# A change to a kernel

A Trainium2 kernel in Tile. Each change is traced through the code before it is run; then its result is given, and at the end why.

## The inputs

From the reference program:

~~~python
D_MODEL = 1024
BATCH = 1
SEQ = 512
DEPTH = 1
CTX_LEN = 256
GRID_W = 64
N_MOD = 6
EPS = 1e-6
LRU_WIDTH = 1024
LRU_BLOCKS = 8
LRU_BLOCK = LRU_WIDTH // LRU_BLOCKS
CONV_WIDTH = 4
CONV_LEFT = 2
LRU_C = 8.0
HG_HEADS = 8
HG_DK = 128
HG_DV = 128
HG_QK_WIDTH = HG_HEADS * HG_DK
HG_V_WIDTH = HG_HEADS * HG_DV
HG_CHUNK = 64
N_EXPERTS = 32
TOP_K = 4
D_FF = 1024
SWIGLU_LIMIT = 7.0
SWIGLU_ALPHA = 1.702
MOE_BLOCK = 128
IN_SIZES = (LRU_WIDTH, LRU_WIDTH, HG_QK_WIDTH, HG_QK_WIDTH, HG_QK_WIDTH, HG_V_WIDTH, HG_V_WIDTH, D_MODEL, D_MODEL)
IN_COLS = sum(IN_SIZES)
kernel_name = "hybrid_rglru_hgrn2_moe_dit_block"
_first_inputs = setup_inputs
_narrow_inputs = setup_inputs
~~~

The reference program's inputs, by name, type and shape:

~~~text
x: float32 [1, 512, 1024]
c: float32 [1, 1024]
ctx: float32 [1, 256, 1024]
c_ctx: float32 [1024]
ada_w: float32 [1, 1024, 6144]
ada_b: float32 [1, 6144]
norm1_g: float32 [1, 1024]
norm2_g: float32 [1, 1024]
w_in: float32 [1, 1024, 9216]
lru_conv_w: float32 [1, 4, 1024]
lru_conv_b: float32 [1, 1024]
lru_wa: float32 [1, 2, 8, 128, 128]
lru_ba: float32 [1, 2, 8, 128]
lru_wx: float32 [1, 2, 8, 128, 128]
lru_bx: float32 [1, 2, 8, 128]
lru_lam: float32 [1, 2, 1024]
hg_lb_logits: float32 [2, 1024]
hg_norm_g: float32 [1, 128]
w_branch_a: float32 [1, 1024, 1024]
w_branch_b: float32 [1, 1024, 1024]
w_out: float32 [1, 1024, 1024]
router_w: float32 [1, 1024, 32]
router_b: float32 [1, 32]
moe_w1: float32 [1, 32, 1024, 2048]
moe_b1: float32 [1, 32, 2048]
moe_w2: float32 [1, 32, 1024, 1024]
moe_b2: float32 [1, 32, 1024]
final_g: float32 [1024]
~~~

## The kernel

This version passes the check below. Parts that the changes do not touch are left out, as marked.

~~~python
from contextlib import ExitStack
import concourse.bass as bass
import concourse.tile as tile
from concourse import mybir
from concourse.masks import make_identity
F32 = mybir.dt.float32
F32R = mybir.dt.float32r
BF16 = mybir.dt.bfloat16
I32 = mybir.dt.int32
U8 = mybir.dt.uint8
AF = mybir.ActivationFunctionType
OP = mybir.AluOpType
AX = mybir.AxisListType
PSUM = bass.MemoryType.PSUM
P = 128
D = 1024
KT = D // P
T = 512
TT = T // P
C = 256
CT = C // P
H = 8
E = 32
EPS = 1e-6
GELU_C = 0.7978845608028654
TRASH = 4 * T
def body(ctx, tc, a, out, dbg):
    nc = tc.nc
    V, S, G, PE = nc.vector, nc.scalar, nc.gpsimd, nc.tensor
    def pool(stack, name, bufs=1, **kw):
        return stack.enter_context(tc.tile_pool(name=name, bufs=bufs, reuse_waits="tile", **kw))
    cst = pool(ctx, "cst")
    ident = cst.tile([P, P], F32, name="ident")
    make_identity(nc, ident)
    ones = cst.tile([P, P], F32, name="ones")
    V.memset(ones, 1.0)
    epsc = cst.tile([P, 1], F32, name="epsc")
    V.memset(epsc, EPS)
    vecT = cst.tile([P, P], F32, name="vecT")
    sT = cst.tile([P, KT, 2], F32, name="sT")
    mod01 = cst.tile([P, 2, KT, 2], F32, name="mod01")
    scA = cst.tile([P, KT, 2], F32, name="scA")
    ngh = cst.tile([P, 1], F32, name="ngh")
    lbT = cst.tile([P, H], F32, name="lbT")
    omT = cst.tile([P, H], F32, name="omT")
    c2T = cst.tile([P, H], F32, name="c2T")
    lp = cst.tile([P, 16], F32, name="lp")
    ln = cst.tile([P, 16], F32, name="ln")
    bah = cst.tile([P, 32], F32, name="bah")
    def newton_rstd(st, r, var, n):
        q = st.tile([P, n], F32, name="nr_q", bufs=2)
        S.activation(q, var, AF.Sqrt)
        V.reciprocal(r, q)
        V.tensor_mul(q, r, r)
        V.tensor_mul(q, q, var)
        V.tensor_scalar(q, q, -0.5, 1.5, op0=OP.mult, op1=OP.add)
        V.tensor_mul(r, r, q)
# ... lines 58 to 62 left out
    def bank(p=None, name="aux"):
        return (p or psB).tile([P, 512], F32, name=name)
    ybp = pool(yst, "ybp")
    yb = ybp.tile([P, KT, T], F32, name="yb")
    hst = ExitStack()
    hp = pool(hst, "hp", side="right")
    hT = [hp.tile([P, KT, T], F32R, name=f"hT{i}") for i in range(2)]
    hcT = [hp.tile([P, KT, C], F32R, name=f"hcT{i}") for i in range(2)]
    mrow = {}
    with ExitStack() as st:
        s1 = pool(st, "s1")
        vec = s1.tile([P, P], F32, name="vec")
# ... lines 75 to 86 left out
        abias = s1.tile([1, 2 * D], F32, name="abias")
        S.dma_start(abias, a["ada_b"][:, 0:2 * D])
        xt = [s1.tile([P, D], F32, name=f"xt{t}") for t in range(TT + CT)]
# ... lines 90 to 93 left out
        for half in range(2):
            for k in range(KT):
                aw[half, k] = s1.tile([P, 2, 512], F32, name="aw", bufs=8)
# ... lines 97 to 103 left out
        th = s1.tile([P, 16], F32, name="th16")
# ... lines 105 to 109 left out
        e2 = s1.tile([P, 2, H], F32, name="e2")
        lg = vecT[:, 112:128].rearrange("p (l g) -> p l g", l=2)
        mx = s1.tile([P, H], F32, name="mx")
# ... lines 113 to 120 left out
        z = s1.tile([P, 16], F32, name="z16")
        ss = s1.tile([P, 16], F32, name="ss16")
        lam = vecT[:, 64:80]
        S.activation(z, lam, AF.Abs)
        S.activation(z, z, AF.Exp, scale=-1.0 / 64)
        for _ in range(6):
# ... lines 127 to 137 left out
        V.scalar_tensor_tensor(lp, lp, 2.0, z, op0=OP.mult, op1=OP.add)
        V.tensor_scalar_mul(lp, lp, 4.0)
        V.tensor_scalar_mul(ln, lp, -1.0)
        ssq = s1.tile([P, TT + CT], F32, name="ssq")
        rst = s1.tile([P, TT + CT], F32, name="rst")
        junk = s1.tile([P, D], F32, name="junk")
        xT = s1.tile([P, KT, T], F32, name="xT")
        cT = s1.tile([P, KT, C], F32, name="cT")
# ... lines 146 to 160 left out
        for half in range(2):
# ... lines 162 to 171 left out
            mr = s1.tile([P, 256], F32, name="mr", bufs=2)
# ... lines 173 to 185 left out
            for s, (src, dst, n) in enumerate(((xT, hT, T), (cT, hcT, C))):
                for k in range(half * 4, half * 4 + 4):
                    A_, B_ = scA[:, k, s:s + 1], mod01[:, 0, k, s:s + 1]
# ... lines 189 to 197 left out
    def wpiece(src, shape=None, dst=None, bufs=4):
        raw = wp.tile([P, 512], F32, name="w_raw", bufs=4)
        nc.sync.dma_start(raw if shape is None else raw.rearrange("p (s c) -> p s c", s=shape), src)
        hi = (dst or wp).tile([P, 512], F32R, name="w_hi", bufs=bufs)
        lo = (dst or wp).tile([P, 512], F32R, name="w_lo", bufs=bufs)
        S.copy(hi, raw)
        V.tensor_sub(lo, raw, hi.bitcast(F32))
        return hi, lo
    def mm3(acc, l, r, first, last):
        for i, (x, y) in enumerate(((l[0], r[0]), (l[0], r[1]), (l[1], r[0]))):
            PE.matmul(acc, x, y, start=first and i == 0, stop=last and i == 2)
    w_in = a["w_in"][0].rearrange("r (s c) -> r s c", c=D)
    def project(cols, act, n=4, ctx_cols=0, tform=False, shape=None):
        accs = [bank(psA, "acc") for _ in range(n)]
        caccs = [bank() for _ in range(CT)] if ctx_cols else []
        for k in range(KT):
            w = wpiece(cols(k), shape)
            f, l = k == 0, k == KT - 1
            for c in range(n):
                cs = slice(c * P, (c + 1) * P)
                if tform:
                    mm3(accs[c], [h[:, k, cs] for h in act], w, f, l)
                else:
                    mm3(accs[c], [x[:, cs] for x in w], [h[:, k, :] for h in act], f, l)
            for c in range(len(caccs)):
                mm3(caccs[c], [h[:, k, c * P:(c + 1) * P] for h in hcT], w, f, l)
        return accs, caccs
    def win(s, c0):
        return lambda k: w_in[k * P:(k + 1) * P, s, c0:c0 + 512]
    with ExitStack() as st:
        hg = pool(st, "hg")
        v = hg.tile([P, TT, D], F32, name="v")
        vc = hg.tile([P, CT, D], F32, name="vc")
        bm = [hg.tile([P, T], F32, name=f"bm{d}") for d in range(2)]
        tri = [hg.tile([P, P], U8, name=f"tri{d}") for d in range(2)]
        trn = [hg.tile([P, P], F32, name=f"trn{d}") for d in range(2)]
        sb = [[hg.tile([P, T], F32, name=f"sb{d}{i}") for i in range(2)] for d in range(2)]
        lbb = hg.tile([P, D], F32, name="lbb")
        c2b = hg.tile([P, D], F32, name="c2b")
        with ExitStack() as s2:
            lt = pool(s2, "lt")
            for d in range(2):
                V.memset(bm[d], 1.0)
                V.memset(bm[d].rearrange("p (b c) -> p b c", c=P)[:, :, (0, P - 1)[d]:(0, P - 1)[d] + 1], 0.0)
                tf = lt.tile([P, P], F32, name="tf")
                G.affine_select(out=tf, in_=ones, pattern=[[(1, -1)[d], P]], base=0,
                                channel_multiplier=(-1, 1)[d], compare_op=OP.is_ge, fill=0.0)
                V.tensor_copy(tri[d], tf)
                G.affine_select(out=trn[d], in_=ones, pattern=[[(-1, 1)[d], P]], base=0,
                                channel_multiplier=(1, -1)[d], compare_op=OP.is_gt, fill=0.0)
                for i in range(2):
                    V.memset(sb[d][i], 0.0)
            l2 = lt.tile([P, 2, D], F32, name="l2")
            nc.gpsimd.dma_start(l2, a["hg_lb_logits"][None, :, :].to_broadcast([P, 2, D]))
            mxb = lt.tile([P, D], F32, name="mxb")
            V.tensor_max(mxb, l2[:, 0], l2[:, 1])
            V.tensor_sub(l2, l2, mxb[:, None, :].to_broadcast([P, 2, D]))
            S.activation(l2, l2, AF.Exp)
            V.tensor_add(mxb, l2[:, 0], l2[:, 1])
# ... lines 257 to 259 left out
        with ExitStack() as s2:
            l3 = pool(s2, "l3")
            ab = l3.tile([1, 4 * D], F32, name="ab")
            S.dma_start(ab, a["ada_b"][:, 2 * D:])
            for i in range(2):
                pm = bank(psA, "acc")
                for k in range(KT):
                    w = l3.tile([P, 2 * D], F32, name="aw2", bufs=2)
                    S.dma_start(w, a["ada_w"][0, k * P:(k + 1) * P, (2 + 2 * i) * D:(4 + 2 * i) * D])
                    for j in range(4):
                        o_ = pm[32 * j:32 * j + 1, :]
                        if k == 0:
                            PE.matmul(o_, ones[0:1, 0:1], ab[:, i * 2 * D + j * 512:][:, :512], start=True, stop=False,
                                      tile_position=(0, 32 * j))
                        PE.matmul(o_, sT[:, k, 0:1], w[:, j * 512:(j + 1) * 512], start=False, stop=k == KT - 1,
                                  tile_position=(0, 32 * j))
                mrow[i] = cst.tile([P, 512], F32, name=f"mrow{i}")
                for j in range(4):
                    (S.copy if j % 2 else V.tensor_copy)(mrow[i][32 * j:32 * j + 1, :], pm[32 * j:32 * j + 1, :])
        hw = pool(st, "hw", 2)
        for half in range(2):
            cs = slice(half * 512, half * 512 + 512)
            accs, caccs = project(win(5, half * 512), hT, ctx_cols=512, tform=True)
            for t in range(TT):
                (S.copy if t % 2 else V.tensor_copy)(v[:, t, cs], accs[t])
            for t in range(CT):
                (S.copy if t % 2 else V.tensor_copy)(vc[:, t, cs], caccs[t])
        sbi = [0, 0]
        reach = (((0, 64), (32, 64), (64, 128), (96, 128)), ((0, 32), (0, 64), (64, 96), (64, 128)))
        def head(p, hh, u, k, q2, sg, S0):
            h = 2 * p + hh
            o = bank(name="aux")
            hcols = slice(h * P, (h + 1) * P)
            first = True
            for d in range(2):
                c = 2 * d + hh
                rv = slice(None, None, -1) if d else slice(None)
                lf, kh, qh = u[:, c, :], k[:, c, :], q2[:, hh, :]
                gb = hw.tile([P, T], F32, name="gb")
                V.tensor_tensor_scan(gb[:, rv], bm[d][:, rv], lf[:, rv], 0.0, op0=OP.mult, op1=OP.add)
                g8 = gb.rearrange("p (c t) -> p c t", t=64)
                g4 = gb.rearrange("p (b t) -> p b t", t=P)
                mid, bnd, end = (31, 63, 127) if d == 0 else (32, 64, 0)
                f0, f1 = (0, 1) if d == 0 else (1, 0)
                Bt = hw.tile([P, T], F32, name="Bt")
                At = hw.tile([P, T], F32, name="At")
                Ot = hw.tile([P, TT, 2, 64], F32, name="Ot")
                Kt = hw.tile([P, T], F32, name="Kt")
                Gt = hw.tile([P, T], F32, name="Gt")
                eg = hw.tile([P, TT], F32, name="eg")
                b8 = lambda t: t.rearrange("p (c t) -> p c t", t=64)
                b4 = lambda t: t.rearrange("p (b t) -> p b t", t=P)
                V.tensor_sub(b8(Bt), g8, g8[:, :, mid:mid + 1].to_broadcast([P, 8, 64]))
                S.activation(At, Bt, AF.Exp)
                S.activation(Bt, Bt, AF.Exp, scale=-1.0)
                V.scalar_tensor_tensor(At, At, 0.5, qh, op0=OP.mult, op1=OP.mult)
                V.tensor_mul(Bt, Bt, kh)
                o4 = Ot.rearrange("p b c t -> p b (c t)")
                V.tensor_sub(o4, g4, g4[:, :, bnd:bnd + 1].to_broadcast([P, TT, P]))
                S.activation(Ot[:, :, f0, :], Ot[:, :, f0, :], AF.Exp, scale=-1.0)
                S.activation(Ot[:, :, f1, :], Ot[:, :, f1, :], AF.Exp)
                q4, k4 = (x.rearrange("p (b c t) -> p b c t", c=2, t=64) for x in (qh, kh))
                V.tensor_mul(Ot[:, :, f0, :], Ot[:, :, f0, :], k4[:, :, f0, :])
                V.scalar_tensor_tensor(Ot[:, :, f1, :], Ot[:, :, f1, :], 0.5, q4[:, :, f1, :], op0=OP.mult, op1=OP.mult)
                V.tensor_sub(b4(Kt), g4[:, :, end:end + 1].to_broadcast([P, TT, P]), g4)
                S.activation(Kt, Kt, AF.Exp)
                V.tensor_mul(Kt, Kt, kh)
# ... lines 327 to 330 left out
                for b in range(TT):
                    c0 = b * P
                    for j in range(4):
                        s0 = slice(c0 + 32 * j, c0 + 32 * j + 32)
                        t0, t1 = reach[d][j]
                        PE.matmul(sc[32 * j:32 * j + 32, c0 + t0:c0 + t1], Bt[:, s0], At[:, c0 + t0:c0 + t1],
                                  start=True, stop=True, tile_position=(0, 32 * j))
                    PE.matmul(sc[64 * f0:64 * f0 + 64, c0 + 64 * f1:c0 + 64 * f1 + 64], Ot[:, b, f0, :], Ot[:, b, f1, :],
# ... lines 339 to 353 left out
                kt = hw.tile([P, 3 * P], F32, name="kt")
# ... lines 355 to 359 left out
                for i, b in enumerate(order):
# ... lines 361 to 364 left out
                    if i < 3:
                        sn = hw.tile([P, P], F32, name="sn", bufs=4)
                        V.scalar_tensor_tensor(sn, st_, eg[:, b:b + 1], up[:, i * P:(i + 1) * P], op0=OP.mult, op1=OP.add)
                        st_ = sn
            sq = hw.tile([P, T], F32, name="sq")
# ... lines 370 to 376 left out
            if "o" in dbg:
                od = hw.tile([P, T], F32, name="od")
                V.tensor_copy(od, o)
                nc.sync.dma_start(dbg["o"][:, h, :], od)
        for p in range(H // 2):
            accs, caccs = project(lambda k: w_in[k * P:(k + 1) * P, 3:5, p * 256:p * 256 + 256], hT, ctx_cols=512, shape=2)
            u = hg.tile([P, 4, T], F32, name="u")
            kk = hg.tile([P, 4, T], F32, name="kk")
# ... lines 385 to 392 left out
            uc = hg.tile([P, CT, 512], F32, name="uc")
            kc = hg.tile([P, CT, 512], F32, name="kc")
# ... lines 395 to 420 left out
            S0 = hg.tile([P, 4, P], F32, name="S0")
# ... lines 422 to 425 left out
            q2 = hg.tile([P, 2, T], F32, name="q2")
            sg = hg.tile([P, 2, T], F32, name="sg")
# ... lines 428 to 436 left out
    ya = yap.tile([P, KT, T], F32, name="ya")
    mp = pool(yst, "mp")
    thm = [mp.tile([P, KT, T], F32, name=f"thm{i}") for i in range(2)]
    with ExitStack() as st:
        rg = pool(st, "rg")
        W = C + T
        us = []
        for half in range(2):
            accs, caccs = project(win(0, half * 512), hT, ctx_cols=512)
            axc = rg.tile([P, CT, 512], F32, name="axc")
            for t in range(CT):
                (S.copy if t % 2 else V.tensor_copy)(axc[:, t, :], caccs[t])
            for c in range(4):
# ... lines 450 to 453 left out
                u = rg.tile([P, W], F32, name="ru", bufs=8)
# ... lines 455 to 463 left out
        def lru(g):
            u = us[g]
            wg = rg.tile([P, 2, 2, P], F32, name="wg", bufs=2)
            for i, n in enumerate(("lru_wa", "lru_wx")):
                nc.sync.dma_start(wg[:, i], a[n][0, :, g].rearrange("d i j -> i d j"))
            rt = rg.tile([P, 2, W], F32, name="rt")
            it = rg.tile([P, 2, W], F32, name="it")
            mt = rg.tile([P, 2, W], F32, name="mt")
            for d in range(2):
# ... lines 473 to 485 left out
                a2 = rg.tile([P, W], F32, name="a2")
# ... lines 487 to 489 left out
            hs = rg.tile([P, 2, W], F32, name="hs")
# ... lines 491 to 499 left out
            V.tensor_add(ya[:, g, :], hs[:, 0, C:], hs[:, 1, C:])
        def merge_gate(i, half):
            accs, _ = project(win(7 + i, half * 512), hT)
            for c in range(4):
                S.activation(thm[i][:, half * 4 + c, :], accs[c], AF.Tanh, scale=0.5)
        def branch_gate(half):
            accs, _ = project(win(1, half * 512), hT)
            for c in range(4):
                g = half * 4 + c
                x = accs[c]
                t1 = rg.tile([P, T], F32, name="ge1", bufs=2)
                S.activation(t1, x, AF.Square)
                V.tensor_scalar(t1, t1, GELU_C * 0.044715, GELU_C, op0=OP.mult, op1=OP.add)
                V.tensor_mul(t1, t1, x)
                S.activation(t1, t1, AF.Tanh)
                V.scalar_tensor_tensor(t1, t1, 1.0, x, op0=OP.add, op1=OP.mult)
                V.scalar_tensor_tensor(ya[:, g, :], t1, 0.5, ya[:, g, :], op0=OP.mult, op1=OP.mult)
# ... lines 517 to 526 left out
    mg = [op_.tile([P, KT, T], F32R, name=f"mg{i}") for i in range(2)]
    with ExitStack() as st:
        bp = pool(st, "bp")
        yz = []
        for i, y in enumerate((yb, ya)):
            hi = bp.tile([P, KT, T], F32R, name=f"yh{i}")
            lo = bp.tile([P, KT, T], F32R, name=f"yl{i}")
            for k in range(KT):
                S.copy(hi[:, k, :], y[:, k, :])
                V.tensor_sub(lo[:, k, :], y[:, k, :], hi[:, k, :].bitcast(F32))
            yz.append((hi, lo))
        for half in range(2):
            for i, (w, th) in enumerate((("w_branch_b", thm[1]), ("w_branch_a", thm[0]))):
                accs, _ = project(lambda k: a[w][0, k * P:(k + 1) * P, half * 512:half * 512 + 512], yz[i])
                for c in range(4):
                    j = half * 4 + c
                    V.scalar_tensor_tensor(th[:, j, :], th[:, j, :], 1.0, accs[c], op0=OP.add, op1=OP.mult)
                    if i:
                        V.tensor_add(th[:, j, :], th[:, j, :], thm[1][:, j, :])
                        S.copy(mg[0][:, j, :], th[:, j, :])
                        V.tensor_sub(mg[1][:, j, :], th[:, j, :], mg[0][:, j, :].bitcast(F32))
    if "mg" in dbg:
        nc.sync.dma_start(dbg["mg"], thm[0])
    yst.close()
    mo = pool(ctx, "mo")
    base = mo.tile([P, TT, D], F32, name="base")
    hp3 = [mo.tile([P, TT, D], BF16, name=f"hp{i}") for i in range(3)]
    m5b = mo.tile([P, D], F32, name="m5b")
    L = mo.tile([P, TT, E], F32, name="L")
    Gd = mo.tile([P, TT, E], F32, name="Gd")
    info = mo.tile([P, TT, E, 6], BF16, name="info")
    pos = mo.tile([P, TT, E], F32, name="pos")
    cnt = mo.tile([1, E], I32, name="cnt")
    b1p = mo.tile([96, 2 * D], BF16, name="b1p")
    sel = mo.tile([96, E], BF16, name="sel")
    acc = tc.dram_tile([TRASH + P, 256], F32, name="acc")
    def split3(dst, src, tmp):
        for i in range(3):
            S.copy(dst[i], src)
            if i < 2:
                V.tensor_sub(tmp, src, dst[i])
                src = tmp
    V.memset(sel, 0.0)
    for i in range(3):
        G.affine_select(out=sel[32 * i:32 * i + 32, :], in_=ones[32 * i:32 * i + 32, :E], pattern=[[-1, E]], base=0,
                        channel_multiplier=1, compare_op=OP.is_equal, fill=0.0)
    with ExitStack() as st:
        wk = pool(st, "b1")
        b1t = wk.tile([E, 2 * D], F32, name="b1t", bufs=1)
        b1u = wk.tile([E, 2 * D], F32, name="b1u", bufs=1)
        S.dma_start(b1t, a["moe_b1"][0])
        split3([b1p[32 * i:32 * i + 32, :] for i in range(3)], b1t, b1u)
    with ExitStack() as st:
        wo = pool(st, "wo")
        wk = pool(st, "wk", 2)
        zt = wk.tile([P, 256], F32, name="zt", bufs=1)
        V.memset(zt, 0.0)
        G.dma_start(acc.rearrange("(p a) c -> p a c", p=P), zt[:, None, :].to_broadcast([P, (TRASH + P) // P, 256]))
        for t in range(TT):
            nc.sync.dma_start(base[:, t, :], a["x"][0, t * P:(t + 1) * P, :])
        m2b = wk.tile([P, D], F32, name="m2b", bufs=1)
        m3b = wk.tile([P, D], F32, name="m3b", bufs=1)
        m4b = wk.tile([P, D], F32, name="m4b", bufs=1)
        n2b = wk.tile([P, D], F32, name="hr", bufs=1)
        S.dma_start(n2b, a["norm2_g"].to_broadcast([P, D]))
        for i, dst in enumerate((m2b, m3b, m4b, m5b)):
            for hf in range(2):
                j = 2 * (i % 2) + hf
                G.partition_broadcast(dst[:, hf * 512:(hf + 1) * 512], mrow[i // 2][32 * j:32 * j + 1, :], channels=P)
        V.tensor_scalar_mul(m2b, m2b, 0.5)
        V.scalar_tensor_tensor(m4b, m4b, 1.0, n2b, op0=OP.add, op1=OP.mult)
        rw = wk.tile([P, KT, E], F32, name="rw", bufs=1)
        S.dma_start(rw, a["router_w"][0].rearrange("(k p) e -> p k e", p=P))
        rb = wk.tile([P, E], F32, name="rb", bufs=1)
        S.dma_start(rb, a["router_b"].to_broadcast([P, E]))
        io32 = wk.tile([P, E], F32, name="io32", bufs=1)
        G.iota(io32, [[1, E]], base=0, channel_multiplier=0, allow_small_or_imprecise_dtypes=True)
        pid4 = wk.tile([P, 1], F32, name="pid4", bufs=1)
        G.iota(pid4, [[0, 1]], base=0, channel_multiplier=4, allow_small_or_imprecise_dtypes=True)
        onesb = wk.tile([P, P], BF16, name="onesb", bufs=1)
        V.memset(onesb, 1.0)
        before = wk.tile([P, P], BF16, name="before", bufs=1)
        G.affine_select(out=before, in_=onesb, pattern=[[1, P]], base=0, channel_multiplier=-1,
                        compare_op=OP.is_gt, fill=0.0)
        wos = [[wpiece(a["w_out"][0, k * P:(k + 1) * P, hf * 512:(hf + 1) * 512],
                       **({} if k < 2 else {"dst": wo, "bufs": 2 * KT - 4})) for hf in range(2)] for k in range(KT)]
        v8 = wk.tile([P, TT, 8], F32, name="v8", bufs=1)
        i8 = wk.tile([P, TT, 8], mybir.dt.uint32, name="i8", bufs=1)
        for t in range(TT):
            ts_ = slice(t * P, (t + 1) * P)
            for hf in range(2):
# ... lines 618 to 621 left out
                tmp = wk.tile([P, 512], F32, name="otmp")
                V.tensor_mul(tmp, po, m2b[:, hs_])
                V.tensor_add(base[:, t, hs_], base[:, t, hs_], tmp)
            sq = wk.tile([P, D], F32, name="hn")
            var = wk.tile([P, 1], F32, name="var")
            r = wk.tile([P, 1], F32, name="rs")
# ... lines 628 to 632 left out
            if "h2" in dbg:
                nc.sync.dma_start(dbg["h2"][ts_, :], sq)
                nc.sync.dma_start(dbg["x1"][ts_, :], base[:, t, :])
            h2T = wk.tile([P, KT, P], F32, name="h2T", bufs=1)
            for hf in range(2):
                pt = bank()
                for k in range(4):
                    PE.transpose(pt[:, k * P:(k + 1) * P], sq[:, hf * 512 + k * P:hf * 512 + (k + 1) * P], ident)
                (S.copy if hf else V.tensor_copy)(h2T[:, hf * 4:hf * 4 + 4, :].rearrange("p k t -> p (k t)"), pt)
            pl = bank()
            for k in range(KT):
                PE.matmul(pl[:, :E], h2T[:, k, :], rw[:, k, :], start=k == 0, stop=k == KT - 1)
            V.tensor_add(L[:, t, :], pl[:, :E], rb)
            V.max(v8[:, t, :], L[:, t, :])
            V.max_index(i8[:, t, :], v8[:, t, :], L[:, t, :])
            split3([h[:, t, :] for h in hp3], sq, wk.tile([P, D], F32, name="hr", bufs=1))
        if "logits" in dbg:
            nc.sync.dma_start(dbg["logits"].rearrange("(a p) e -> p a e", p=P), L)
        ex = wk.tile([P, TT, 4], F32, name="ex", bufs=1)
        V.tensor_sub(ex, v8[:, :, 0:4], v8[:, :, 0:1].to_broadcast([P, TT, 4]))
        S.activation(ex, ex, AF.Exp)
        den = wk.tile([P, TT, 1], F32, name="den", bufs=1)
        V.tensor_reduce(den, ex, axis=AX.X, op=OP.add)
        V.reciprocal(den, den)
        V.tensor_mul(ex, ex, den.to_broadcast([P, TT, 4]))
        fi = wk.tile([P, TT, 4], F32, name="fi", bufs=1)
        V.tensor_copy(fi, i8[:, :, 0:4])
        oh = wk.tile([P, TT, 4, E], F32, name="oh", bufs=1)
        og = wk.tile([P, TT, 4, E], F32, name="og", bufs=1)
        mk = wk.tile([P, TT, E], F32, name="mk", bufs=1)
        mkb = wk.tile([P, TT, E], BF16, name="mkb", bufs=1)
        for t in range(TT):
            V.tensor_tensor(oh[:, t], io32[:, None, :].to_broadcast([P, 4, E]), fi[:, t, :, None].to_broadcast([P, 4, E]),
                            op=OP.is_equal)
            V.tensor_mul(og[:, t], oh[:, t], ex[:, t, :, None].to_broadcast([P, 4, E]))
        V.tensor_reduce(mk, oh.rearrange("p t k e -> p t e k"), axis=AX.X, op=OP.add)
        V.tensor_reduce(Gd, og.rearrange("p t k e -> p t e k"), axis=AX.X, op=OP.add)
        V.tensor_copy(mkb, mk)
        pp = bank()
        fl = lambda t: t.rearrange("p t e -> p (t e)")
        PE.matmul(pp[:, :P], before, fl(mkb), start=True, stop=False)
        for t in range(TT):
            for t2 in range(t):
                PE.matmul(pp[:, t * E:(t + 1) * E], onesb, mkb[:, t2, :], start=False, stop=t == TT - 1 and t2 == t - 1)
        V.scalar_tensor_tensor(fl(pos), pp[:, :P], 1.0, fl(mk), op0=OP.add, op1=OP.mult)
        V.tensor_scalar_add(fl(pos), fl(pos), -1.0)
        pn = bank()
        for t in range(TT):
            PE.matmul(pn[:, :E], onesb, mkb[:, t, :], start=t == 0, stop=t == TT - 1)
        V.tensor_copy(cnt, pn[0:1, :E])
        for t in range(TT):
            V.memset(info[:, t, :, 0:1], 4.0 * P * t)
        V.tensor_copy(info[:, :, :, 1:2].rearrange("p t e o -> p (t e o)"), pid4.to_broadcast([P, TT * E]))
        V.memset(info[:, :, :, 2:3], 1.0)
        gr = wk.tile([P, TT, E], F32, name="gr", bufs=1)
        split3([info[:, :, :, 3 + i] for i in range(3)], Gd, gr)
    pre.close()
    with ExitStack() as st:
        ew = pool(st, "ew")
        ek = pool(st, "ek", 2)
        ps = pool(st, "ps", 1, space=PSUM)
        iota = ek.tile([P, P], F32, name="iota", bufs=1)
        G.iota(iota, [[1, P]], base=0, channel_multiplier=0, allow_small_or_imprecise_dtypes=True)
        tr0 = ek.tile([P, 1], F32, name="tr0", bufs=1)
        gp = ek.tile([P, 1], F32, name="gp", bufs=1)
        G.iota(tr0, [[0, 1]], base=TRASH, channel_multiplier=1, allow_small_or_imprecise_dtypes=True)
        for g in range(4):
            V.memset(gp[32 * g:32 * g + 32, :], float(g))
        V.tensor_sub(gp, gp, tr0)
        def gather(sel_pos, s0, n):
            oh = ek.tile([P, TT, 64], BF16, name="oh")
            for t in range(TT):
                V.tensor_scalar(oh[:, t, :n], iota[:, s0:s0 + n], sel_pos(t), None, op0=OP.is_equal)
            ht = ek.tile([P, KT, 64], F32, name="ht")
            for hf in range(2):
                pg = ps.tile([P, 4, P], F32, name="pg", bufs=2)
                for k in range(4):
                    ks = slice((hf * 4 + k) * P, (hf * 4 + k + 1) * P)
                    for t in range(TT):
                        for i in range(3):
                            PE.matmul(pg[:, k, :n], hp3[i][:, t, ks], oh[:, t, :n],
                                      start=t == 0 and i == 0, stop=t == TT - 1 and i == 2)
                S.copy(ht[:, hf * 4:hf * 4 + 4, :n], pg[:, :, :n])
            return oh, ht
        def slots(e, oh, b):
            pi = ps.tile([P, 6], F32, name="pi")
            for t in range(TT):
                for g in range(4):
                    PE.matmul(pi[32 * g:32 * g + 32, :], oh[:, t, b:b + 32], info[:, t, e, :],
                              start=t == 0, stop=t == TT - 1, tile_position=(0, 32 * g))
            tt = ek.tile([P, 2], F32, name="tt", bufs=4)
            idx = ek.tile([P, 1], I32, name="idx", bufs=4)
            gv = ek.tile([P, 1], F32, name="gv", bufs=4)
            V.tensor_scalar(tt[:, 0:1], pi[:, 2:3], gp, tr0, op0=OP.mult, op1=OP.add)
            V.tensor_reduce(tt[:, 1:2], pi[:, 0:2], axis=AX.X, op=OP.add)
            V.tensor_add(idx, tt[:, 0:1], tt[:, 1:2])
            V.tensor_reduce(gv, pi[:, 3:6], axis=AX.X, op=OP.add)
            return idx, gv
        def up(e, ht, b, w1):
            q = ps.tile([P, 512], F32, name="q", bufs=2)
            gs = [slice(32 * g, 32 * g + 32) for g in range(4)]
            for g in range(4):
                PE.matmul(q[gs[g], :], sel[:, e:e + 1].to_broadcast([96, 32]), b1p[:, g * 512:(g + 1) * 512],
                          start=True, stop=False, tile_position=(0, 32 * g))
            for k in range(KT):
                for g in range(4):
                    PE.matmul(q[gs[g], :], ht[:, k, b:b + 32], w1[k][:, g * 512:(g + 1) * 512],
                              start=False, stop=k == KT - 1, tile_position=(0, 32 * g))
            qv = q.rearrange("p (j two) -> p j two", two=2)
            hg, sg, hu, at = (ek.tile([P, 256], F32, name=n) for n in ("hg", "sg", "hu", "at"))
            V.tensor_scalar_min(hg, qv[:, :, 0], 7.0)
            S.activation(sg, hg, AF.Sigmoid, scale=1.702)
            V.tensor_scalar(hu, qv[:, :, 1], 7.0, -7.0, op0=OP.min, op1=OP.max)
            V.scalar_tensor_tensor(hu, hu, 1.0, hg, op0=OP.add, op1=OP.mult)
            V.tensor_mul(hu, hu, sg)
            V.transpose(at, hu)
            return at
        def down(at, w2, idx, gv):
            y = ps.tile([P, 256], F32, name="y", bufs=2)
            for k in range(KT):
                for g in range(4):
                    PE.matmul(y[32 * g:32 * g + 32, :], at[:, k * 32:(k + 1) * 32], w2[k][:, g * 256:(g + 1) * 256],
                              start=k == 0, stop=k == KT - 1, tile_position=(0, 32 * g))
            ys = ek.tile([P, 256], F32, name="ys")
            S.mul(ys, y, gv)
            G.indirect_dma_start(out=acc, out_offset=bass.IndirectOffsetOnAxis(ap=idx, axis=0),
                                 in_=ys, in_offset=None, compute_op=OP.add)
        def blocks(e, oh, ht, bs, w1, w2):
            s_ = [slots(e, oh, b) for b in bs]
            ats = [up(e, ht, b, w1) for b in bs]
            for (idx, gv), at in zip(s_, ats):
                down(at, w2, idx, gv)
        cv = [nc.values_load(cnt[0:1, e:e + 1], min_val=0, max_val=T) for e in range(E)]
        for e in range(E):
            w1, w2 = [], []
            for k in range(KT):
                w = ew.tile([P, 2 * D], F32, name="w1", bufs=9)
                nc.sync.dma_start(w, a["moe_w1"][0, e, k * P:(k + 1) * P, :])
                w1.append(w)
            w2v = a["moe_w2"][0, e].rearrange("(g j r) d -> j g r d", g=4, r=32)
            for k in range(KT):
                w = ew.tile([P, D], F32, name="w2", bufs=9)
                nc.sync.dma_start(w, w2v[k])
                w2.append(w)
            here = lambda t: pos[:, t, e:e + 1]
            oh, ht = gather(here, 0, 64)
            blocks(e, oh, ht, (0, 32), w1, w2)
            def more(s0):
                with tc.If(cv[e] > s0):
                    if s0 < 128:
                        oh, ht = gather(here, s0, 32)
                        blocks(e, oh, ht, (0,), w1, w2)
                        more(s0 + 32)
                    else:
                        left = ek.tile([P, TT], F32, name="left")
                        V.tensor_scalar_add(left, pos[:, :, e], -float(s0))
                        with tc.For_i(0, (cv[e] - (s0 - 31)) // 32, 1):
                            oh, ht = gather(lambda t: left[:, t:t + 1], 0, 32)
                            V.tensor_scalar_add(left, left, -32.0)
                            blocks(e, oh, ht, (0,), w1, w2)
            more(64)
            if e == 0:
                b2 = ek.tile([E, D], F32, name="b2", bufs=1)
                S.dma_start(b2, a["moe_b2"][0])
                gT = ek.tile([E, T], F32, name="gT", bufs=1)
                pt = ps.tile([P, 512], F32, name="q", bufs=2)
                for t in range(TT):
                    PE.transpose(pt[:E, t * P:(t + 1) * P], Gd[:, t, :], ident)
                V.tensor_copy(gT, pt[:E, :])
                for t in range(TT):
                    for hf in range(2):
                        hs_ = slice(hf * 512, (hf + 1) * 512)
                        pb_ = ps.tile([P, 512], F32, name="q", bufs=2)
                        PE.matmul(pb_, gT[:, t * P:(t + 1) * P], b2[:, hs_], start=True, stop=True)
                        tmp = ek.tile([P, 512], F32, name="btmp")
                        V.tensor_mul(tmp, pb_, m5b[:, hs_])
                        V.tensor_add(base[:, t, hs_], base[:, t, hs_], tmp)
    with ExitStack() as st:
        fp = pool(st, "fp", 2)
        fg = fp.tile([P, D], F32, name="fg", bufs=1)
        S.dma_start(fg, a["final_g"][None, :].to_broadcast([P, D]))
        av = acc[0:TRASH, :].rearrange("(t p g) c -> t p (g c)", p=P, g=4)
        for t in range(TT):
            y = fp.tile([P, D], F32, name="fy")
            nc.sync.dma_start(y, av[t])
            V.tensor_mul(y, y, m5b)
            V.tensor_add(y, y, base[:, t, :])
            sq = fp.tile([P, D], F32, name="fsq")
            var = fp.tile([P, 1], F32, name="fvar")
            r = fp.tile([P, 1], F32, name="fr")
# ... lines 823 to 827 left out
INS = ["x", "c", "ctx", "c_ctx", "ada_w", "ada_b", "norm1_g", "norm2_g", "w_in", "lru_conv_w", "lru_conv_b",
       "lru_wa", "lru_ba", "lru_wx", "lru_bx", "lru_lam", "hg_lb_logits", "hg_norm_g", "w_branch_a", "w_branch_b",
       "w_out", "router_w", "router_b", "moe_w1", "moe_b1", "moe_w2", "moe_b2", "final_g"]
def kernel(**inputs):
    import numpy as np
    import concourse.bacc as bacc
    from concourse.bass_utils import run_bass_kernel_spmd
    nc = bacc.Bacc("TRN2", target_bir_lowering=False, num_devices=1)
    arrays, args = {}, {}
    for name in INS:
        x = np.ascontiguousarray(inputs[name])
        arrays[f"in_{name}_dram"] = x
        args[name] = nc.dram_tensor(f"in_{name}_dram", x.shape, mybir.dt.from_np(x.dtype), kind="ExternalInput").ap()
    out = nc.dram_tensor("out_0_dram", (1, T, D), F32, kind="ExternalOutput").ap()
    with tile.TileContext(nc) as tc, ExitStack() as ctx:
        body(ctx, tc, args, out, {})
    r = run_bass_kernel_spmd(nc, [arrays], core_ids=[0])
    return r.results[0]["out_0_dram"]
~~~

## The check

Each version is built for the chip and then run in the instruction-level simulator with its race detector on. The run must end, and the outputs must be finite and agree with the reference within bounds. A version can fail by a data race, a semaphore race, a deadlock, NaN or inf, wrong values, a read of memory that it has not written, or a refusal by the build. The simulator fills memory that was never written with NaN and refuses most reads of bytes that still belong to an earlier tile. Tile gives a tile its slot at its first write; tiles of one tag take their slots in the order in which the code first writes them, while other ready work may be reordered; a deadlock over slots is found when the kernel is built.

## Change 1, to the kernel above

~~~diff
--- before.py
+++ after.py
@@ -257,6 +257,13 @@
             V.reciprocal(mxb, mxb)
             V.tensor_mul(lbb, l2[:, 0], mxb)
             V.scalar_tensor_tensor(c2b, l2[:, 1], 0.5, mxb, op0=OP.mult, op1=OP.mult)
+        for half in range(2):
+            cs = slice(half * 512, half * 512 + 512)
+            accs, caccs = project(win(5, half * 512), hT, ctx_cols=512, tform=True)
+            for t in range(TT):
+                (S.copy if t % 2 else V.tensor_copy)(v[:, t, cs], accs[t])
+            for t in range(CT):
+                (S.copy if t % 2 else V.tensor_copy)(vc[:, t, cs], caccs[t])
         with ExitStack() as s2:
             l3 = pool(s2, "l3")
             ab = l3.tile([1, 4 * D], F32, name="ab")
@@ -277,13 +284,6 @@
                 for j in range(4):
                     (S.copy if j % 2 else V.tensor_copy)(mrow[i][32 * j:32 * j + 1, :], pm[32 * j:32 * j + 1, :])
         hw = pool(st, "hw", 2)
-        for half in range(2):
-            cs = slice(half * 512, half * 512 + 512)
-            accs, caccs = project(win(5, half * 512), hT, ctx_cols=512, tform=True)
-            for t in range(TT):
-                (S.copy if t % 2 else V.tensor_copy)(v[:, t, cs], accs[t])
-            for t in range(CT):
-                (S.copy if t % 2 else V.tensor_copy)(vc[:, t, cs], caccs[t])
         sbi = [0, 0]
         reach = (((0, 64), (32, 64), (64, 128), (96, 128)), ((0, 32), (0, 64), (64, 96), (64, 128)))
         def head(p, hh, u, k, q2, sg, S0):
@@ -556,7 +556,7 @@
     Gd = mo.tile([P, TT, E], F32, name="Gd")
     info = mo.tile([P, TT, E, 6], BF16, name="info")
     pos = mo.tile([P, TT, E], F32, name="pos")
-    cnt = mo.tile([1, E], I32, name="cnt")
+    cnt = mo.tile([1, E + 1], I32, name="cnt")
     b1p = mo.tile([96, 2 * D], BF16, name="b1p")
     sel = mo.tile([96, E], BF16, name="sel")
     acc = tc.dram_tile([TRASH + P, 256], F32, name="acc")
@@ -679,7 +679,8 @@
         pn = bank()
         for t in range(TT):
             PE.matmul(pn[:, :E], onesb, mkb[:, t, :], start=t == 0, stop=t == TT - 1)
-        V.tensor_copy(cnt, pn[0:1, :E])
+        V.tensor_copy(cnt[:, :E], pn[0:1, :E])
+        V.tensor_reduce(cnt[:, E:E + 1], pn[0:1, :E], axis=AX.X, op=OP.max)
         for t in range(TT):
             V.memset(info[:, t, :, 0:1], 4.0 * P * t)
         V.tensor_copy(info[:, :, :, 1:2].rearrange("p t e o -> p (t e o)"), pid4.to_broadcast([P, TT * E]))
@@ -691,82 +692,81 @@
         ew = pool(st, "ew")
         ek = pool(st, "ek", 2)
         ps = pool(st, "ps", 1, space=PSUM)
-        iota = ek.tile([P, P], F32, name="iota", bufs=1)
-        G.iota(iota, [[1, P]], base=0, channel_multiplier=0, allow_small_or_imprecise_dtypes=True)
+        iota = ek.tile([P, 160], F32, name="iota", bufs=1)
+        G.iota(iota, [[1, 160]], base=0, channel_multiplier=0, allow_small_or_imprecise_dtypes=True)
         tr0 = ek.tile([P, 1], F32, name="tr0", bufs=1)
         gp = ek.tile([P, 1], F32, name="gp", bufs=1)
         G.iota(tr0, [[0, 1]], base=TRASH, channel_multiplier=1, allow_small_or_imprecise_dtypes=True)
         for g in range(4):
             V.memset(gp[32 * g:32 * g + 32, :], float(g))
         V.tensor_sub(gp, gp, tr0)
-        def gather(sel_pos, s0, n):
-            oh = ek.tile([P, TT, 64], BF16, name="oh")
+        def gather(sel_pos, s0, n, rare=""):
+            oh = ek.tile([P, TT, n], BF16, name="oh" + rare)
             for t in range(TT):
-                V.tensor_scalar(oh[:, t, :n], iota[:, s0:s0 + n], sel_pos(t), None, op0=OP.is_equal)
-            ht = ek.tile([P, KT, 64], F32, name="ht")
+                V.tensor_scalar(oh[:, t, :], iota[:, s0:s0 + n], sel_pos(t), None, op0=OP.is_equal)
+            ht = ek.tile([P, KT, n], F32, name="ht" + rare)
             for hf in range(2):
                 pg = ps.tile([P, 4, P], F32, name="pg", bufs=2)
                 for k in range(4):
                     ks = slice((hf * 4 + k) * P, (hf * 4 + k + 1) * P)
                     for t in range(TT):
                         for i in range(3):
-                            PE.matmul(pg[:, k, :n], hp3[i][:, t, ks], oh[:, t, :n],
+                            PE.matmul(pg[:, k, :n], hp3[i][:, t, ks], oh[:, t, :],
                                       start=t == 0 and i == 0, stop=t == TT - 1 and i == 2)
-                S.copy(ht[:, hf * 4:hf * 4 + 4, :n], pg[:, :, :n])
+                S.copy(ht[:, hf * 4:hf * 4 + 4, :], pg[:, :, :n])
             return oh, ht
-        def slots(e, oh, b):
+        def keep():
+            return (ek.tile([P, 256], F32, name="at", bufs=6), ek.tile([P, 1], I32, name="idx", bufs=8),
+                    ek.tile([P, 1], F32, name="gv", bufs=8))
+        def slots(e, oh, b, kp):
             pi = ps.tile([P, 6], F32, name="pi")
             for t in range(TT):
                 for g in range(4):
                     PE.matmul(pi[32 * g:32 * g + 32, :], oh[:, t, b:b + 32], info[:, t, e, :],
                               start=t == 0, stop=t == TT - 1, tile_position=(0, 32 * g))
             tt = ek.tile([P, 2], F32, name="tt", bufs=4)
-            idx = ek.tile([P, 1], I32, name="idx", bufs=4)
-            gv = ek.tile([P, 1], F32, name="gv", bufs=4)
+            _, idx, gv = kp
             V.tensor_scalar(tt[:, 0:1], pi[:, 2:3], gp, tr0, op0=OP.mult, op1=OP.add)
             V.tensor_reduce(tt[:, 1:2], pi[:, 0:2], axis=AX.X, op=OP.add)
             V.tensor_add(idx, tt[:, 0:1], tt[:, 1:2])
             V.tensor_reduce(gv, pi[:, 3:6], axis=AX.X, op=OP.add)
-            return idx, gv
-        def up(e, ht, b, w1):
-            q = ps.tile([P, 512], F32, name="q", bufs=2)
-            gs = [slice(32 * g, 32 * g + 32) for g in range(4)]
-            for g in range(4):
-                PE.matmul(q[gs[g], :], sel[:, e:e + 1].to_broadcast([96, 32]), b1p[:, g * 512:(g + 1) * 512],
-                          start=True, stop=False, tile_position=(0, 32 * g))
+        GS = [slice(32 * g, 32 * g + 32) for g in range(4)]
+        def up(e, ht, bs, w1, kps):
+            qs = [ps.tile([P, 512], F32, name="q", bufs=3) for _ in bs]
+            for q in qs:
+                for g in range(4):
+                    PE.matmul(q[GS[g], :], sel[:, e:e + 1].to_broadcast([96, 32]), b1p[:, g * 512:(g + 1) * 512],
+                              start=True, stop=False, tile_position=(0, 32 * g))
             for k in range(KT):
-                for g in range(4):
-                    PE.matmul(q[gs[g], :], ht[:, k, b:b + 32], w1[k][:, g * 512:(g + 1) * 512],
-                              start=False, stop=k == KT - 1, tile_position=(0, 32 * g))
-            qv = q.rearrange("p (j two) -> p j two", two=2)
-            hg, sg, hu, at = (ek.tile([P, 256], F32, name=n) for n in ("hg", "sg", "hu", "at"))
-            V.tensor_scalar_min(hg, qv[:, :, 0], 7.0)
-            S.activation(sg, hg, AF.Sigmoid, scale=1.702)
-            V.tensor_scalar(hu, qv[:, :, 1], 7.0, -7.0, op0=OP.min, op1=OP.max)
-            V.scalar_tensor_tensor(hu, hu, 1.0, hg, op0=OP.add, op1=OP.mult)
-            V.tensor_mul(hu, hu, sg)
-            V.transpose(at, hu)
-            return at
-        def down(at, w2, idx, gv):
-            y = ps.tile([P, 256], F32, name="y", bufs=2)
+                for q, b in zip(qs, bs):
+                    for g in range(4):
+                        PE.matmul(q[GS[g], :], ht[:, k, b:b + 32], w1[k][:, g * 512:(g + 1) * 512],
+                                  start=False, stop=k == KT - 1, tile_position=(0, 32 * g))
+            for q, (at, _, _) in zip(qs, kps):
+                qv = q.rearrange("p (j two) -> p j two", two=2)
+                hg, sg, hu = (ek.tile([P, 256], F32, name=n) for n in ("hg", "sg", "hu"))
+                V.tensor_scalar_min(hg, qv[:, :, 0], 7.0)
+                S.activation(sg, hg, AF.Sigmoid, scale=1.702)
+                V.tensor_scalar(hu, qv[:, :, 1], 7.0, -7.0, op0=OP.min, op1=OP.max)
+                V.scalar_tensor_tensor(hu, hu, 1.0, hg, op0=OP.add, op1=OP.mult)
+                V.tensor_mul(hu, hu, sg)
+                V.transpose(at, hu)
+        def down(w2, kps):
+            ys = [ps.tile([P, 256], F32, name="y", bufs=2) for _ in kps]
             for k in range(KT):
-                for g in range(4):
-                    PE.matmul(y[32 * g:32 * g + 32, :], at[:, k * 32:(k + 1) * 32], w2[k][:, g * 256:(g + 1) * 256],
-                              start=k == 0, stop=k == KT - 1, tile_position=(0, 32 * g))
-            ys = ek.tile([P, 256], F32, name="ys")
-            S.mul(ys, y, gv)
-            G.indirect_dma_start(out=acc, out_offset=bass.IndirectOffsetOnAxis(ap=idx, axis=0),
-                                 in_=ys, in_offset=None, compute_op=OP.add)
-        def blocks(e, oh, ht, bs, w1, w2):
-            s_ = [slots(e, oh, b) for b in bs]
-            ats = [up(e, ht, b, w1) for b in bs]
-            for (idx, gv), at in zip(s_, ats):
-                down(at, w2, idx, gv)
-        cv = [nc.values_load(cnt[0:1, e:e + 1], min_val=0, max_val=T) for e in range(E)]
-        for e in range(E):
+                for y, (at, _, _) in zip(ys, kps):
+                    for g in range(4):
+                        PE.matmul(y[GS[g], :], at[:, k * 32:(k + 1) * 32], w2[k][:, g * 256:(g + 1) * 256],
+                                  start=k == 0, stop=k == KT - 1, tile_position=(0, 32 * g))
+            for y, (_, idx, gv) in zip(ys, kps):
+                yo = ek.tile([P, 256], F32, name="yo")
+                S.mul(yo, y, gv)
+                G.indirect_dma_start(out=acc, out_offset=bass.IndirectOffsetOnAxis(ap=idx, axis=0),
+                                     in_=yo, in_offset=None, compute_op=OP.add)
+        def load(e):
             w1, w2 = [], []
             for k in range(KT):
-                w = ew.tile([P, 2 * D], F32, name="w1", bufs=9)
+                w = ew.tile([P, 2 * D], F32, name="w1", bufs=10)
                 nc.sync.dma_start(w, a["moe_w1"][0, e, k * P:(k + 1) * P, :])
                 w1.append(w)
             w2v = a["moe_w2"][0, e].rearrange("(g j r) d -> j g r d", g=4, r=32)
@@ -774,39 +774,61 @@
                 w = ew.tile([P, D], F32, name="w2", bufs=9)
                 nc.sync.dma_start(w, w2v[k])
                 w2.append(w)
+            return w1, w2
+        cv = [nc.values_load(cnt[0:1, e:e + 1], min_val=0, max_val=T) for e in range(E)]
+        LAST = 160
+        for e in range(E):
+            w1, w2 = load(e)
             here = lambda t: pos[:, t, e:e + 1]
-            oh, ht = gather(here, 0, 64)
-            blocks(e, oh, ht, (0, 32), w1, w2)
-            def more(s0):
-                with tc.If(cv[e] > s0):
-                    if s0 < 128:
-                        oh, ht = gather(here, s0, 32)
-                        blocks(e, oh, ht, (0,), w1, w2)
-                        more(s0 + 32)
-                    else:
-                        left = ek.tile([P, TT], F32, name="left")
-                        V.tensor_scalar_add(left, pos[:, :, e], -float(s0))
-                        with tc.For_i(0, (cv[e] - (s0 - 31)) // 32, 1):
-                            oh, ht = gather(lambda t: left[:, t:t + 1], 0, 32)
-                            V.tensor_scalar_add(left, left, -32.0)
-                            blocks(e, oh, ht, (0,), w1, w2)
-            more(64)
+            oh, ht = gather(here, 0, 96)
+            kps = [keep() for _ in range(5)]
+            for b in range(2):
+                slots(e, oh, 32 * b, kps[b])
+            up(e, ht, (0, 32), w1, kps[:2])
+            def more_up(b):
+                with tc.If(cv[e] > 32 * b):
+                    o, h, b0 = (oh, ht, 64) if b == 2 else (*gather(here, 32 * b, 32, "r"), 0)
+                    slots(e, o, b0, kps[b])
+                    up(e, h, (b0,), w1, kps[b:b + 1])
+                    if b < 4:
+                        more_up(b + 1)
+            def more_down(b):
+                with tc.If(cv[e] > 32 * b):
+                    down(w2, kps[b:b + 1])
+                    if b < 4:
+                        more_down(b + 1)
+            more_up(2)
+            down(w2, kps[:2])
+            more_down(2)
             if e == 0:
                 b2 = ek.tile([E, D], F32, name="b2", bufs=1)
                 S.dma_start(b2, a["moe_b2"][0])
                 gT = ek.tile([E, T], F32, name="gT", bufs=1)
-                pt = ps.tile([P, 512], F32, name="q", bufs=2)
+                pt = ps.tile([P, 512], F32, name="q", bufs=3)
                 for t in range(TT):
                     PE.transpose(pt[:E, t * P:(t + 1) * P], Gd[:, t, :], ident)
                 V.tensor_copy(gT, pt[:E, :])
                 for t in range(TT):
                     for hf in range(2):
                         hs_ = slice(hf * 512, (hf + 1) * 512)
-                        pb_ = ps.tile([P, 512], F32, name="q", bufs=2)
+                        pb_ = ps.tile([P, 512], F32, name="q", bufs=3)
                         PE.matmul(pb_, gT[:, t * P:(t + 1) * P], b2[:, hs_], start=True, stop=True)
-                        tmp = ek.tile([P, 512], F32, name="btmp")
+                        tmp = ek.tile([P, 512], F32, name="btmp", bufs=1)
                         V.tensor_mul(tmp, pb_, m5b[:, hs_])
                         V.tensor_add(base[:, t, hs_], base[:, t, hs_], tmp)
+        with tc.If(nc.values_load(cnt[0:1, E:E + 1], min_val=0, max_val=T) > LAST):
+            for e in range(E):
+                with tc.If(cv[e] > LAST):
+                    left = ek.tile([P, TT], F32, name="left")
+                    V.tensor_scalar_add(left, pos[:, :, e], -float(LAST))
+                    with tc.For_i(0, (cv[e] - (LAST - 31)) // 32, 1):
+                        w1, w2 = load(e)
+                        oh, ht = gather(lambda t: left[:, t:t + 1], 0, 32, "r")
+                        V.tensor_scalar_add(left, left, -32.0)
+                        kp = keep()
+                        slots(e, oh, 0, kp)
+                        up(e, ht, (0,), w1, [kp])
+                        down(w2, [kp])
     with ExitStack() as st:
         fp = pool(st, "fp", 2)
         fg = fp.tile([P, D], F32, name="fg", bufs=1)
~~~

### Trace

1. The diff in its order.
 - The `v`/`vc` projection loop moves ahead of the `l3` block. It touches PSUM tags `acc` and aux, the `wp` tags, and `v`, `vc`.
 - `cnt` grows to `[1, 33]` I32. Column 32 gets the maximum of `pn[0:1, :E]` through `V.tensor_reduce`.
 - `iota` becomes 160 wide. `gather` allocates `n` columns under `oh`/`ht`, or `ohr`/`htr` for rare blocks.
 - `keep()` makes `at` (6 slots), `idx` (8) and `gv` (8). `slots`, `up` and `down` take them.
 - `up` interleaves two blocks over `q` (3 banks). `down` interleaves over `y` (2 banks), with output tile `yo`.
 - `load(e)`: `w1` has 10 slots, `w2` 9.
 - The main loop uses `more_up` and `more_down` for blocks 2 to 4. `btmp` goes to one buffer.
 - A final `tc.If` on `cnt[0:1, 32]` handles counts above 160 and reloads weights in a `For_i`.

2. Moved projection. It reads `hT`, `hcT` and `w_in`, all available before either position. It writes `v[:, t, cs]` and `vc[:, t, cs]`, whose pool `hg` is already open. The moved code uses nothing from `hw`, and the `l3` block reads neither `v` nor `vc`. `project` takes four `acc` tiles and reads each out before the second half. `pm` then takes one `acc` tile per `i`, copied to `mrow[i]`. The row-to-row accumulation in `pm` is unchanged. No consumer precedes its producer.

3. `cnt`. `V.tensor_copy(cnt[:, :E], pn[0:1, :E])` writes columns 0–31, and the reduce writes column 32. One PSUM tensor input is legal for VectorE, and the output is in SBUF, so the PSUM write-dtype rule does not apply. Could the I32 output trip a low-precision check? The operation is a maximum of integers no larger than 512; nothing accumulates, and the type has four bytes. The Trainium skill's VectorE page gives fp32 compute, exact for integers below 2^24, so the value is exact. Whether the builder objects to I32 here is not shown in the printed lines; it remains a small risk. Both writes precede `values_load`.

4. `gather`. First call: `n=96`, `s0=0`. `oh[:, t, :]` has 96 columns from `iota[:, 0:96]`. Each `pg[:, k, :96]` sits in a 128-column quarter of one 2 KiB bank (4·128·4 = 2048 bytes). Each k group of 12 matmuls finishes before the next `start`, so the bit clearing described by the Trainium skill's PSUM page destroys no open group. `S.copy` reads only `:n`. Rare calls: block 3 reads `iota[:, 96:128]`, block 4 reads `iota[:, 128:160]`, the exact end. Block 2 uses `oh[:, t, 64:96]` and `ht[:, k, 64:96]`, both written by the 96-wide call.

5. PSUM count: `pg` 2, `pi` 1, `q` 3, `y` 2, eight banks of one each. That is the whole of the eight. It fits only if nothing is held after `pre.close()`. The lines that create `psA` and `psB` are left out; the passing version took seven, so at most one bank could be in doubt. `psB` serves `bank()` up to `pn`, just before `pre.close()`, which points to its closing there.

6. `up` order. `qs` are two separate banks. For each, the four bias matmuls start in quadrants 0–3, then every k adds with `start=False`. Alternating q0 and q1 leaves one open group per bank and quadrant. k=0, k=4 and k=7 all address `GS[g]` of the correct `q`, with `stop` at 7. `down` does the same over two `y` banks, first with `start=k == 0`. The row tile is 0 for all of these, so no row-tile collision arises.

7. SBUF in bytes per partition, small tiles padded to 32.
 - `ew`: 10·8192 + 9·4096 = 118784.
 - `ek`: iota 640, tr0 and gp 64, oh 1536, ohr 512, ht 6144, htr 2048, at 6144, tt 128, idx 256, gv 256, hg/sg/hu 6144, yo 2048, left 64, b2 4096, gT 2048, btmp 2048: 34176.
 - `mo`: 16384 + 24576 + 4096 + 512 + 512 + 1536 + 512 + 160 + 4096 + 64 = 52448.
 - Printed `cst`: 512·3 + 32 + 64 + 128 + 64 + 32·4 + 64·2 + 128 + 4096 = 6304.
 Sum 211712. The usable space in the Trainium skill's SBUF page is about 208 KiB, so about 1,100 remain. It fits unless the omitted lines 58–62 hold more than that in a lasting pool.

8. Slot pressure. Expert 0 writes `at` 0 and 1, then 2, 3, 4 inside the Ifs. Expert 1 writes `at` 5, then needs slot 0, released after expert 0's `down(w2, kps[:2])`, which is earlier in the code and does not depend on expert 1. Its later three need slots 1, 2, 3, released by `down` and `more_down` of expert 0. `idx`: five per expert over eight slots, the same argument. `w1`: expert 1 gets two free slots, the other six as `up`/`more_up` of expert 0 release. `w2`: one free slot, the rest after `down` and `more_down`. No holder waits on a later claimant. In the last expert the pattern repeats.

9. Can `more_down` read an `at` never written? `more_up(b)` and `more_down(b)` both nest on `cv[e] > 32 * b` for b = 2, 3, 4, with the same `cv[e]`. With count 70: b=2 is written and read, b=3 is skipped in both. With 140: all three. With 60: neither. At run time each read has its write. A tile whose slot is taken in one If and released after another relies on Tile carrying the dependency across blocks; no printed line contradicts it.

10. Tail. For count 161: `(161 - 129) // 32` = 1; 192 gives 1; 193 gives 2; 512 gives 11, covering slots 160–511. `left` is `pos - 160`, decremented after `gather` has read it; unselected tokens stay negative. Slots 0–159 were done by blocks 0–4, so none is doubled or missed. Weights are reloaded in each trip, so no released `w1` is read.

11. Registers. The 33rd `values_load` comes while 32 `cv` values stay live for the tail. Its own value is used only by the outer comparison. In the earlier code all 32 were live at e=0 with the `For_i` counter and bound inside; the inner peak is therefore about equal, provided the outer value is dropped after the test.

12. Scatter. Two consecutive `G.indirect_dma_start` with `compute_op=OP.add` may touch common rows of `acc` across experts. The Trainium skill's DMA page warns that overlapping accumulates lose writes unless the earlier semaphore is awaited. `acc` is a Tile DRAM tile and both are traced accesses of it, so the second waits. Within one DMA, rows are distinct: token rows 4t+g, or `TRASH + p`. `yo` has two buffers, each rewritten after its DMA.

13. Weighing. No certain fault was found. The riskiest new access is `more_down` reading `at`, `idx` and `gv` first written in a separate If; the identical test `cv[e] > 32 * b` closes it. Remaining doubts are the margin of about 1,100 bytes, the eighth bank, and the builder's handling of slots across Ifs. The forecast is a pass.

Verdict before the run: it passes the check (chance of passing: 73 in 100).

### Result

The version passed the check.

## Why change 1 passed

A near version deadlocked:

~~~text
DeadlockException: Deadlock detected!
Tile oh_7942 (needed by I-7941, BassTileConditionalBlock from kernel.py::789) is waiting for a slot of tag 'oh' (without tag= or offset=, a tile's tag is its name) of pool 'ek' (bufs=2); only 1 of that tag's slots is held (by oh_7615), but this control-flow block can't start until as many are free as its body uses.
If the tiles on a line above must be live at the same time, raise bufs= for their tag or give some of them another tag.
  line 864, in kernel: with tile.TileContext(nc) as tc, ExitStack() as ctx:
~~~

From that version to this one (the hunks that bear on the fault; 3 others are left out):

~~~diff
--- before.py
+++ after.py
@@ -701,9 +701,9 @@
             V.memset(gp[32 * g:32 * g + 32, :], float(g))
         V.tensor_sub(gp, gp, tr0)
-        def gather(sel_pos, s0, n):
-            oh = ek.tile([P, TT, 96], BF16, name="oh")
+        def gather(sel_pos, s0, n, rare=""):
+            oh = ek.tile([P, TT, n], BF16, name="oh" + rare)
             for t in range(TT):
-                V.tensor_scalar(oh[:, t, :n], iota[:, s0:s0 + n], sel_pos(t), None, op0=OP.is_equal)
-            ht = ek.tile([P, KT, 96], F32, name="ht")
+                V.tensor_scalar(oh[:, t, :], iota[:, s0:s0 + n], sel_pos(t), None, op0=OP.is_equal)
+            ht = ek.tile([P, KT, n], F32, name="ht" + rare)
             for hf in range(2):
                 pg = ps.tile([P, 4, P], F32, name="pg", bufs=2)
@@ -788,5 +788,5 @@
             def more_up(b):
                 with tc.If(cv[e] > 32 * b):
-                    o, h, b0 = (oh, ht, 64) if b == 2 else (*gather(here, 32 * b, 32), 0)
+                    o, h, b0 = (oh, ht, 64) if b == 2 else (*gather(here, 32 * b, 32, "r"), 0)
                     slots(e, o, b0, kps[b])
                     up(e, h, (b0,), w1, kps[b:b + 1])
~~~

The easiest place to break is the `oh` tag, with two slots, around `more_up(2)`. Block 2 reads the expert's 96-wide `oh` inside the `If`, so that tile stays held as the `If` starts. The body also nests the gathers of blocks 3 and 4. In the near version both took the tag `oh`. The message gives the rule: the block "can't start until as many are free as its body uses", with one of two slots "held (by oh_7615)". One was free, and the body's two gathers need two. The last reads of `oh_7615` are block 2's, inside `more_up(2)`, so it cannot be free when that `If` starts. The message places the block at `kernel.py::789`, which by the hunk header is the `with tc.If(cv[e] > 32 * b):` line of `more_up`. It does not give `b`, but the body of the nested `more_up(3)` holds the two gathers.

Here `"oh" + rare` and `"ht" + rare`, called with `"r"`, move those gathers to `ohr` and `htr`. Both have two slots, and no tile read across the `If` holds one. The other tiles carried over fit by count: `at` has 2 held plus 3 in the body against 6, and `idx` and `gv` have 5 against 8.

The original kernel used one tag too, but `blocks(e, oh, ht, (0, 32), w1, w2)` finished with `oh` and `ht` before `more(64)`, so neither was held across the `If`.

On a chip. No chip run of this version is shown, and a pass in the simulator leaves that open.

The trace in hindsight. The forecast was right. Step 8 decided the slot question, but it argued by order of release for `at`, `idx`, `w1` and `w2`. It never tested `oh` and `ht`, nor the rule that a control-flow block needs its slots free before it starts. Step 4 saw the rare tags only as widths and ranges. The space total in step 7 recounts to 211712 bytes, about 1,100 below the limit. The pass settles its doubt about the margin, the eighth bank in step 5, the I32 maximum in step 3 and the slots across Ifs in step 9, for the build and simulator only. Steps 5 and 7 leaned on left-out lines; step 11 guessed at register use.

To carry over. When a change makes a conditional block read a tile allocated before it, add that held tile to the slots of the same tag that the whole body needs, nested Ifs included, and compare the sum with `bufs`: a larger sum does not always deadlock, but it can, as in the near version.
